# A change to a kernel

A Trainium2 kernel in raw Bass. Each change is traced through the code before it is run; then its result is given, and at the end why.

## The inputs

From the reference program:

~~~python
D_MODEL = 1024
BATCH = 1
SEQ = 256
DEPTH = 2
N_A_LAYERS = DEPTH // 2
N_B_LAYERS = DEPTH - N_A_LAYERS
D_FF = 2816
FFN_HALF = 0.5
SSM_EXPAND = 2
SSM_D_INNER = SSM_EXPAND * D_MODEL
SSM_HEAD_DIM = 64
SSM_HEADS = SSM_D_INNER // SSM_HEAD_DIM
SSM_GROUPS = 4
SSM_STATE = 128
SSM_CONV = 4
SSM_CHUNK = 256
SSM_CONV_DIM = SSM_D_INNER + 2 * SSM_GROUPS * SSM_STATE
SSM_IN_DIM = SSM_D_INNER + SSM_CONV_DIM + SSM_HEADS
ATT_HEAD_DIM = 64
ATT_HEADS = D_MODEL // ATT_HEAD_DIM
ATT_KV_HEADS = ATT_HEADS // 8
ATT_GROUP = ATT_HEADS // ATT_KV_HEADS
ATT_WINDOW = 128
ATT_BLOCK = ATT_WINDOW
REL_BUCKETS = 32
REL_MAX_DIST = ATT_WINDOW
EPS = 1e-6
DEPTH_2 = 1
CHUNK = 64
MLA_HEADS = 8
MLA_Q_RANK = 384
MLA_KV_RANK = 256
MLA_NOPE = 64
MLA_ROPE = 32
MLA_V = 64
MLA_QK = MLA_NOPE + MLA_ROPE
ROPE_THETA = 10000.0
Q_BLOCK = 128
RWKV_HEADS = 8
RWKV_HEAD = 64
RWKV_DIM = RWKV_HEADS * RWKV_HEAD
W_LORA = 64
A_LORA = 64
G_LORA = 128
LN_X_EPS = 64e-5
IN_COLS = MLA_COLS + RWKV_COLS
def setup_inputs(seed=0):
    out = dict(first_inputs(seed))
    for name, value in second_inputs(seed + 1).items():
        if name != "x":
            out[name + "_2"] = value
    return out
def setup_inputs(seed=0):
    import zlib
    import numpy as np
    out = dict(_drawn_inputs(seed))
    spreads = {}
    factors = {'ssm_conv_b': 3.432,
     'kv_norm': 2.757,
     'k_norm': 4.32,
     'attn_norm': 4.977,
     'q_norm': 4.944,
     'sinks': 4.679,
     'g_mix_2': 3.111,
     'g_cq_2': 6.339,
     'g_ckv_2': 3.778,
     'g_qnorm_2': 6.551,
     'g_knorm_2': 5.996,
     'g_attn_out_2': 29.693,
     'w2_2': 3.633,
     'a0_2': 4.321,
     'k_k_2': 25.031,
     'k_a_2': 3.288,
     'ln_x_w_2': 53.821,
     'ln_x_b_2': 56.321,
     'g_ffn_2': 23.89}
    for name, (base, spread) in spreads.items():
        noise = np.random.default_rng([zlib.crc32(name.encode()), seed]).standard_normal(out[name].shape)
        drawn = base * np.exp(spread * noise) if base else spread * noise
        out[name] = __import__('jax').numpy.asarray(drawn.astype(out[name].dtype))
    for name, factor in factors.items():
        out[name] = (out[name] * factor).astype(out[name].dtype)
    return out
~~~

## The kernel

This version passes the check below. Parts that the changes do not touch are left out, as marked.

~~~python
import math
from contextlib import ExitStack
import numpy as np
import concourse.bass as bass
from concourse import mybir
F32 = mybir.dt.float32
F32R = mybir.dt.float32r
BF16 = mybir.dt.bfloat16
I32 = mybir.dt.int32
U32 = mybir.dt.uint32
ALU = mybir.AluOpType
ACT = mybir.ActivationFunctionType
AX = mybir.AxisListType
P = 128
T = 256
TT = T // P
D = 1024
# ... lines 18 to 22 left out
GROUPS = 4
GHEADS = 8
HD = 64
GI = GHEADS * HD
CONV = 4
# ... lines 28 to 41 left out
    at, out = 0, {}
# ... lines 43 to 56 left out
        at, n = CONSTS[name]
# ... lines 58 to 75 left out
    for n, lo in ((16, 1), (32, 16), (64, 32)):
# ... lines 77 to 115 left out
KEPT = 56
AWAY = NKEYS - KEPT
ROUTE_PRE = 3 * PH
PRE = ROUTE_PRE + 8
CHUNK = 16
NCHUNKS = T // CHUNK
# ... lines 122 to 131 stand in the diff
    "attn_out": (2, [1, 1, 1, 1]),
    "rwkv": (1, [4, 4, 3, 3]),
    "mla": (1, [1, 1, 2, 2]),
    "mla_heads": (2, [1, 1, 0, 0]),
    "mix_out": (2, [1, 1, 1, 1]),
    "route": (PH, [1, 1, 2, 1]),
    "gate_u": ((PRE - ROUTE_PRE) // 2, [1, 0, 1, 0]),
    "peer_v": (PRE // 2, [0, 1, 0, 1]),
    "peer_b": ((NKEYS - PRE) // 2, [1, 1, 1, 1]),
}
SPLIT_STAGES = ("ffn0", "ffn1", "ffn2", "ffn3", "ssm", "rwkv", "peer")
PLAIN_STAGES = ("kv", "attn", "peer")
# ... lines 144 to 154 stand in the diff
    norm_no = {s: n for n, s in enumerate([s for s in stages if s not in ("mla", "mix")])}
    sums = [s for s in stages if s not in ("kv", "rwkv", "mla")]
    upd = {s: len([x for x in stages[:stages.index(s)] if x in sums]) for s in stages}
    ffn_no = {s: n for n, s in enumerate([s for s in stages if s.startswith("ffn")])}
    split_norms = {norm_no[s]: len([x for x in SPLIT_STAGES if x in stages and norm_no[x] < norm_no[s]]) for s in norm_no}
    ring_order = [r for s in stages for r in RING_OF.get(s, (s,))]
    def use(stage, slot, i=0, nth=0):
        before = sum(RING_PLAN[r][0] * RING_PLAN[r][1][slot] for r in ring_order[:ring_order.index(stage)])
        return before + nth + i * RING_PLAN[stage][1][slot]
    def use_split(stage, slot, i=0, nth=0):
        order = [r for r in ring_order if r in SPLIT_RINGS]
        before = sum(RING_PLAN[r][0] * RING_PLAN[r][1][slot] for r in order[:order.index(stage)])
# ... lines 167 to 169 left out
    def S(name):
        if name not in sems:
            sems[name] = ctx.enter_context(nc.semaphore(name))
        return sems[name]
    def sb(name, shape, dt=F32):
        return ctx.enter_context(nc.sbuf_tensor(name, shape, dt))
    with ctx:
# ... lines 177 to 184 left out
        x_hi, x_lo = sb("x_hi", [P, 2, T], F32R), sb("x_lo", [P, 2, T], F32R)
        zeros = sb("zeros", [P, 512], BF16)
        stat = sb("stat", [P, 16])
        credit = sb("credit", [P, 1])
        arena = sb("arena", [P, 28064])
        bank = [ctx.enter_context(nc.psum_tensor(f"bank{i}", [P, 512], F32)) for i in range(8)]
        ACC = bank[0:4]
        UP = bank[4:6]
        TP = bank[6:8]
        ROT = bank[4:8]
        def C(name, a=0, b=None):
            at, n = CONSTS[name]
            return con[:, at + a:at + (n if b is None else b)]
        def V(name, a=0, b=None):
            at, n = VECS[name]
            return vec[:, at + a:at + (n if b is None else b)]
        def VD(name, start, n=1):
            return vec[:, bass.ds(VECS[name][0] + start, n)]
        def area(at, *shape):
            n = int(np.prod(shape))
            a = arena[:, at:at + n]
            if len(shape) == 2:
                a = a.rearrange("p (a b) -> p a b", a=shape[0])
            if len(shape) == 3:
                a = a.rearrange("p (a b c) -> p a b c", a=shape[0], b=shape[1])
            return a
        def spread(col, n):
            return col.unsqueeze(2).broadcast_to([col.shape[0], col.shape[1], n])
# ... lines 213 to 216 left out
        def load(sp, slot, src, stage, i=0, nth=0):
            sp.wait_ge(freed[slot], use(stage, slot, i, nth) + 1)
            sp.dma_start(ring[slot][:, 0:src.shape[-1]], src).then_inc(full[slot], 16)
        def arrived(pe, slot, stage, i=0, nth=0):
            pe.wait_ge(full[slot], (use(stage, slot, i, nth) + 1) * 16)
        def multiplied(eng, slot, stage, i=0, nth=0):
            eng.wait_ge(freed[slot], use(stage, slot, i, nth) + 2)
        def make_hi(act, slot, stage, i, nth=0):
            act.wait_ge(full[slot], (use(stage, slot, i, nth) + 1) * 16)
            act.wait_ge(split_read[slot], use_split(stage, slot, i, nth) + 1)
            act.activation(w_hi[slot][:, :], ring[slot][:, :], ACT.Copy).then_inc(hi_made[slot], 1)
        def make_lo(dve, slot, stage, i, nth=0):
            dve.wait_ge(hi_made[slot], use_split(stage, slot, i, nth) + 1)
            dve.tensor_tensor(w_lo[slot][:, :], ring[slot][:, :], w_hi[slot][:, :].bitcast(F32),
                              ALU.subtract).then_inc(freed[slot], 1)
# ... lines 232 to 237 left out
        def lead_next(dve, before):
            for stage in stages[stages.index(before) + 1:][:1]:
                lead_vector(dve, stage, slice(0, 1))
        def project_first(pe, stage, *products, one_bank=False):
# ... lines 242 to 250 left out
            for out, slot, ring_stage, i, nth in products:
                for c in range(DC):
                    if c % 4 == 0:
                        u_split_ready(pe, stage, 2 + c // 2)
                    mm = pe.matmul(out, w_hi[slot][:, c * P:(c + 1) * P], u_lo[:, c, :], start=False, stop=c == DC - 1,
                                   skip_group_check=True)
                mm.then_inc(split_read[slot], 1)
        def split_done(eng, slot, stage, i, nth=0):
            eng.wait_ge(split_read[slot], use_split(stage, slot, i, nth) + 2)
        def passes(pe, out, left, right, start, stop):
            for n, (a, b) in enumerate(((0, 0), (0, 1), (1, 0))):
                mm = pe.matmul(out, left[a], right[b], start=start and n == 0, stop=stop and n == 2,
                               skip_group_check=True)
            return mm
        def project_split(pe, out, slot, stage, i, nth=0):
            multiplied(pe, slot, stage, i, nth)
            for c in range(DC):
                cols = slice(c * P, (c + 1) * P)
                mm = passes(pe, out, (w_hi[slot][:, cols], w_lo[slot][:, cols]), (u_hi[:, c, :], u_lo[:, c, :]),
                            c == 0, c == DC - 1)
            return mm.then_inc(split_read[slot], 1)
        def close_split(pe, b, slot, stage, i, last=False):
            multiplied(pe, slot, stage, i)
            for q in range(4):
                rows, cols = slice((q // 2) * P, (q // 2 + 1) * P), slice((q % 2) * 512, (q % 2 + 1) * 512)
                mm = passes(pe, ACC[q][:, :], (x_hi[:, b, rows], x_lo[:, b, rows]),
                            (w_hi[slot][:, cols], w_lo[slot][:, cols]), False, last)
                if last and q < 3:
                    mm.then_inc(S("acc_done"), 1)
            return mm.then_inc(split_read[slot], 1)
        def project(pe, out, slot, width=P):
# ... lines 282 to 285 left out
        def close_into(pe, left, right, last=False):
# ... lines 287 to 291 left out
        def clear_acc(pe, updates):
            pe.wait_ge(S("h_updated"), 4 * updates + 1)
            for q in range(4):
                pe.matmul(ACC[q][:, :], zeros[:, 0:P], zeros[:, :], start=True, stop=False,
                          skip_group_check=True)
        def out_sync(sp, stage, weight):
            with sp.Fori(0, RING_PLAN[stage][0]) as i:
                for n in range(4):
                    load(sp, n, weight[bass.ds(4 * i + n, 1), :, :], stage, i)
        def left_no(stage, i, n):
            order = [r for r in ring_order if r in OUT_RINGS]
            return sum(4 * RING_PLAN[r][0] for r in order[:order.index(stage)]) + 4 * i + n
        def out_tensor(pe, stage, updates):
            bodies = RING_PLAN[stage][0]
            def body(i, last):
                for n in range(4):
                    pe.wait_ge(S("left_ready"), left_no(stage, i, n) + 1)
                    close_split(pe, n % 2, n, stage, i, last and n == 3)
# ... lines 310 to 313 left out
        def out_scalar(act, stage, src):
            with act.Fori(0, RING_PLAN[stage][0]) as i:
                for n in range(4):
                    make_hi(act, n, stage, i)
                    before = (n + 2) % 4
                    act.wait_ge(split_read[before], use_split(stage, before, i) + (1 if n < 2 else 2))
                    act.activation(x_hi[:, n % 2:n % 2 + 1, :], src[:, bass.ds(4 * i + n, 1), :],
                                   ACT.Copy).then_inc(S("left_hi"), 1)
        def out_vector(dve, stage, src):
# ... lines 323 to 331 left out
        def rstd(act, out, src, n, eps):
            act.activation(out, src, ACT.Ln, scale=1.0 / n, bias=eps)
            act.drain()
            return act.activation(out, out, ACT.Exp, scale=-0.5)
# ... lines 336 to 342 left out
        def norm_scalar(act, s):
# ... lines 344 to 346 left out
            for q in range(4):
                tt = q // 2
# ... lines 349 to 352 left out
                if q % 2 == 0:
                    act.activation(stat[:, 4 + tt:5 + tt], stat[:, q:q + 1], ACT.Identity, scale=1.0 / D,
                                   bias=stat[:, 14:15])
                else:
                    act.activation(stat[:, 8 + tt:9 + tt], stat[:, q:q + 1], ACT.Ln, scale=1.0 / D,
                                   bias=stat[:, 4 + tt:5 + tt])
                    act.drain()
                    act.activation(stat[:, 10 + tt:11 + tt], stat[:, 8 + tt:9 + tt], ACT.Exp,
                                   scale=-0.5).then_inc(S("norm_root"), 1)
            to = u_t if s in PLAIN_STAGES else u_hi
            for q in (1, 3):
                act.wait_ge(S("norm_turned"), 4 * m + q + 1)
                for c in range(4):
                    ins = act.activation(quarter(to, q)[:, c, :], TURNED[q][:, c * P:(c + 1) * P], ACT.Identity,
                                         scale=V(GAIN[s], 4 + c, 5 + c))
                ins.then_inc(S("u_turned"), 1)
            if split and s in PLAIN_STAGES:
                act.wait_ge(S("u_made"), 2 * m + 2)
                for q in range(4):
                    if q % 2:
                        act.wait_ge(S("u_turned"), 2 * m + q // 2 + 1)
                    act.activation(quarter(u_hi, q), quarter(u_t, q), ACT.Copy).then_inc(S("u_t_split"), 1)
        def norm_vector(dve, s):
            m, split = norm_no[s], s in SPLIT_STAGES
            gain = GAIN[s]
            def rows(tt):
                dve.wait_ge(S("norm_root"), 2 * m + tt + 1)
# ... lines 380 to 382 left out
            def turned(q, to):
                dve.wait_ge(S("norm_turned"), 4 * m + q + 1)
                dve.tensor_tensor(quarter(to, q), TURNED[q][:, :].rearrange("p (c t) -> p c t", c=4),
                                  spread(V(gain, 0, 4), P), ALU.mult).then_inc(S("u_made"), 1)
            def lo(q):
                if q % 2:
                    dve.wait_ge(S("u_turned"), 2 * m + q // 2 + 1)
                for c in range(4):
                    ins = dve.scalar_tensor_tensor(quarter(u_lo, q)[:, c, :], TURNED[q][:, c * P:(c + 1) * P],
                                                   V(gain, 4 * (q % 2) + c, 4 * (q % 2) + c + 1),
                                                   quarter(u_hi, q)[:, c, :].bitcast(F32), ALU.mult, ALU.subtract)
                ins.then_inc(S("u_split"), 1)
            rows(0)
            if s in PLAIN_STAGES:
# ... lines 397 to 399 left out
                for q in range(4) if split else ():
                    dve.wait_ge(S("u_t_split"), q + 1)
                    dve.tensor_tensor(quarter(u_lo, q), quarter(u_t, q), quarter(u_hi, q).bitcast(F32),
                                      ALU.subtract).then_inc(S("u_split"), 1)
# ... lines 404 to 413 left out
        def norm_tensor(pe, s):
# ... lines 415 to 417 left out
            for q in range(4):
# ... lines 419 to 421 left out
                for c in range(4):
                    at = (q % 2) * 512 + c * P
                    mm = pe.transpose(TURNED[q][:, c * P:(c + 1) * P], norm_u[:, q // 2, at:at + P], C("ident"))
                mm.then_inc(S("norm_turned"), 1)
            if s in PLAIN_STAGES:
                u_t_ready(pe, s)
        def u_t_ready(eng, s):
            eng.wait_ge(S("u_made"), 2 * norm_no[s] + 2)
# ... lines 430 to 441 stand in the diff
        silu_buf = area(4 * D, 2, T)
        hid_buf = area(4 * D + 2 * T, 2, T)
        def ffn_tile(kind, k, i, b):
            return (2 + b, f"ffn{k}", i, 0) if kind == 2 else (kind, f"ffn{k}", i, b)
        def ffn_next(k, i, b):
            return (0, i + 1, b), (1, i + 1, b), (2, i + b, 1 - b)
        def ffn_sync(sp, k):
            def tile(kind, i, b):
                load(sp, ffn_tile(kind, k, i, b)[0], io[("w1", "w3", "w2")[kind]][k, bass.ds(2 * i + b, 1), :, :],
                     *ffn_tile(kind, k, i, b)[1:])
# ... lines 452 to 479 left out
        def ffn_scalar(act, k):
            def silu(b, i):
                split_done(act, *ffn_tile(1, k, i, b))
                act.activation(silu_buf[:, b, :], UP[b][:, 0:T], ACT.Silu).then_inc(S("silu_ready"), 1)
# ... lines 484 to 494 left out
        def ffn_vector(dve, k):
            stage = f"ffn{k}"
            base = FC * ffn_no[stage]
            def gate(b, i):
# ... lines 499 to 503 left out
                dve.tensor_tensor(x_lo[:, b, :], hid_buf[:, b, :], x_hi[:, b, :].bitcast(F32),
                                  ALU.subtract).then_inc(S("hid_ready"), 1)
            for kind in range(2):
                make_lo(dve, *ffn_tile(kind, k, 0, 1))
            with dve.Fori(0, FC // 2 - 1) as i:
                for b in range(2):
                    gate(b, i)
                    for kind, *at in ffn_next(k, i, b):
                        make_lo(dve, *ffn_tile(kind, k, *at))
            gate(0, FC // 2 - 1)
            make_lo(dve, *ffn_tile(2, k, FC // 2 - 1, 1))
            gate(1, FC // 2 - 1)
            lead_next(dve, stage)
            update_h(dve, 0.5, upd[stage], stage)
        GAIN = {"ffn0": "g_ffn0", "ssm": "g_ssm", "ffn1": "g_ffn1", "kv": "g_kv", "ffn2": "g_ffn2", "attn": "g_attn",
# ... lines 519 to 525 stand in the diff
        decay = area(9664, GHEADS, 384)
        y_grp = area(12736, 4, T)
        y_sq = area(13760, 4, T)
        y_all = area(0, 4 * GROUPS, T)
        y_root = area(15808, T)
        acum_all = area(16384, 4 * GHEADS, T)
        dt_work = area(24576, 5, T)
# ... lines 533 to 689 stand in the diff
            dve.drain()
            dve.tensor_scalar(dt_work[H32, 0, :], dt_work[H32, 2, :], stat[H32, 6:7], -1.0, ALU.mult, ALU.mult)
# ... lines 692 to 771 stand in the diff
        v_all = area(6224, 4, P)
        k_sq = area(6736, 2, T)
        k_root = area(7248, 2, T)
        rel = area(7760, 16)
        bias_line = area(7776, 384)
        bias_all = area(8192, 16, 384)
        line_dram = nc.dram_tensor("line_dram", (16, 384), F32, kind="Internal").ap()
        bias_dram = nc.dram_tensor("bias_dram", (16, P * 384), F32, kind="Internal").ap()
        def kv_sync(sp):
            for n in range(3):
                load(sp, n, io["w_kv"][n, :, :], "kv")
            sp.wait_ge(S("h_updated"), 4 * upd["kv"] + 1)
            sp.dma_start(rel[0:BUCKETS, :], io["rel_bias"]).then_inc(S("rel_loaded"), 16)
        def kv_pool(pool):
# ... lines 786 to 788 left out
            pool.dma_start(bias_all[:, :, :], line_dram.unsqueeze(0).broadcast_to([P, 16, 384])).then_inc(S("line_moved"), 16)
            pool.wait_ge(S("line_moved"), 32)
            pool.dma_start(bias_dram.rearrange("h (p y) -> p h y", p=P), bias_all[:, :, :]).then_inc(S("bias_stored"), 16)
        def kv_tensor(pe):
            for n in range(2):
                arrived(pe, n, "kv")
                project(pe, ROT[n][:, 0:T], n).then_inc(freed[n], 1)
# ... lines 796 to 808 left out
        def kv_scalar(act):
            for n in range(2):
                multiplied(act, n, "kv")
                act.activation(k_sq[:, n, :], ROT[n][:, 0:T], ACT.Square).then_inc(S("qk_squared"), 1)
            act.wait_ge(S("qk_summed"), 1)
            rstd(act, k_root, ROT[3][:, :].rearrange("p (a b) -> p a b", a=2), HD, stat[:, 14:15]).then_inc(S("qk_rooted"), 1)
        def kv_vector(dve):
            dve.wait_ge(S("line_done"), 1)
            dve.tensor_tensor(bias_line[0:16, :], ACC[0][0:16, 0:384], C("outside")[0:16, :],
                              ALU.add).then_inc(S("line_ready"), 1)
# ... lines 819 to 841 left out
        def attn_sync(sp):
# ... lines 843 to 846 left out
            def table(b, i):
                sp.wait_ge(S("scored"), 4 * i + 2 * b + 2)
                for a in range(2):
                    rows = bias_dram[bass.ds(4 * i + 2 * b + a, 1), 127:127 + P * 383].rearrange(
# ... lines 851 to 867 left out
        def attn_tensor(pe):
# ... lines 869 to 876 left out
            def scores(b, i):
# ... lines 878 to 928 left out
            out_tensor(pe, "attn_out", upd["attn"])
# ... lines 930 to 1028 left out
        SYNC["attn"], TENSOR["attn"], SCALAR["attn"], VECTOR["attn"] = attn_sync, attn_tensor, attn_scalar, attn_vector
# ... lines 1030 to 1036 left out
        a_gate, g_gate = area(17544, 4, T), area(18568, 4, T)
# ... lines 1038 to 1079 left out
            def tile(k):
                pe.wait_ge(S("rw_evicted"), k + 1)
                project_split(pe, bank[k % 4][:, 0:T], *in_place(k))
# ... lines 1083 to 1633 left out
            def scores(i):
                for a in range(2):
                    pe.wait_ge(S("mqk_ready"), 2 * i + a + 1)
                    q, k = qk_rope[Q_, a, 0:T], qk_rope[Q_, a, T:512]
                    out = group(i)[a]
                    pe.matmul(out[:, 0:P], q[:, 0:P], k[:, 0:P], start=True, stop=True)
                    pe.matmul(out[:, P:384], q[:, P:T], k, start=True, stop=True).then_inc(S("m_scores"), 1)
# ... lines 1641 to 1754 left out
        SYNC["mla"], TENSOR["mla"], SCALAR["mla"], VECTOR["mla"] = mla_sync, mla_tensor, mla_scalar, mla_vector
# ... lines 1756 to 1759 left out
            out_tensor(pe, "mix_out", upd["mix"])
# ... lines 1761 to 1765 left out
        SYNC["mix"], TENSOR["mix"], SCALAR["mix"], VECTOR["mix"] = mix_sync, mix_tensor, mix_scalar, mix_vector
# ... lines 1767 to 1802 left out
            def ahead(n, i):
                load(sp, 2 * n, io["expert_u"][bass.ds(ROUTE_PRE + 2 * i + n, 1), :, :], "gate_u", i)
# ... lines 1805 to 2180 left out
    conv_w, conv_b = x["ssm_conv_w"][0], x["ssm_conv_b"][0]
# ... lines 2182 to 2220 left out
        "ssm_in": group_tiles, "ssm_dt": tiles(np.concatenate([w_in[:, 5120:5152], np.zeros((D, P - 32), np.float32)], 1))[0],
# ... lines 2222 to 2241 left out
    io = {k[3:]: nc.dram_tensor(k, a.shape, mybir.dt.from_np(a.dtype), kind="ExternalInput").ap()
          for k, a in arrays.items()}
# ... lines 2244 to 2247 left out
~~~

## The check

Each version is built for the chip and then run in the instruction-level simulator with its race detector on. The run must end, and the outputs must be finite and agree with the reference within bounds. A version can fail by a data race, a semaphore race, a deadlock, NaN or inf, wrong values, a read of memory that it has not written, or a refusal by the build. The simulator fills memory that was never written with NaN and refuses most reads of bytes that still belong to an earlier tile.

## Change 1, to the kernel above

~~~diff
--- before.py
+++ after.py
@@ -122,10 +122,7 @@
 GROUP = 8
 RING_PLAN = {
     **{f"ffn{k}": (FC // 2, [2, 2, 1, 1]) for k in range(4)},
-    "dt": (1, [0, 0, 1, 0]),
-    "ssm_first": (1, [2, 2, 1, 1]),
-    "ssm": (GROUPS - 1, [3, 3, 2, 2]),
-    "ssm_last": (1, [1, 1, 1, 1]),
+    "ssm": (1, [11, 10, 10, 10]),
     "ssm_out": (GROUPS, [1, 1, 1, 1]),
     "kv": (1, [1, 1, 1, 0]),
     "attn": (4, [1, 1, 0, 0]),
@@ -144,11 +141,11 @@
 LOG_AND_EXP = "natural_log_exp_and_others"
 OUT_RINGS = ("ssm_out", "attn_out", "mix_out")
 FIRST_CONSTS = 4 * P
-SPLIT_RINGS = SPLIT_STAGES + ("dt", "ssm_first", "ssm_last", "mla", "peer_v", "peer_b") + OUT_RINGS
-RING_OF = {"ssm": ("dt", "ssm_first", "ssm", "ssm_last", "ssm_out"), "attn": ("attn", "attn_out"), "mla": ("mla", "mla_heads"), "mix": ("mix_out",),
+SPLIT_RINGS = SPLIT_STAGES + ("mla", "peer_v", "peer_b") + OUT_RINGS
+RING_OF = {"ssm": ("ssm", "ssm_out"), "attn": ("attn", "attn_out"), "mla": ("mla", "mla_heads"), "mix": ("mix_out",),
            "peer": ("route", "gate_u", "peer_v", "peer_b")}
 LEAD = {**{f"ffn{k}": [(0, f"ffn{k}"), (1, f"ffn{k}"), (2, f"ffn{k}")] for k in range(4)},
-        "ssm": [(0, "ssm_first"), (1, "ssm_first"), (2, "dt")],
+        "ssm": [(n, "ssm") for n in range(4)],
         "rwkv": [(n, "rwkv") for n in range(4)]}
 STAGES = ["ffn0", "ssm", "ffn1", "kv", "ffn2", "attn", "ffn3", "rwkv", "mla", "mix", "peer"]
 def program(nc, io, stages=STAGES):
@@ -430,12 +427,12 @@
             eng.wait_ge(S("u_turned"), 2 * norm_no[s] + 2)
         def u_split_ready(eng, stage, quarters=4):
             eng.wait_ge(S("u_split"), 4 * split_norms[norm_no[stage]] + quarters)
-        def update_h(dve, scale, updates, ring_stage):
+        def update_h(dve, scale, updates, ring_stage, last_slot=3):
             for q in range(4):
                 if q < 3:
                     dve.wait_ge(S("acc_done"), 3 * updates + q + 1)
                 else:
-                    split_done(dve, 3, ring_stage, RING_PLAN[ring_stage][0] - 1)
+                    split_done(dve, last_slot, ring_stage, RING_PLAN[ring_stage][0] - 1)
                 part = half_of(h, q)
                 dve.scalar_tensor_tensor(part, ACC[q][:, :], scale, part, ALU.mult,
                                          ALU.add).then_inc(S("h_updated"), 1)
@@ -519,7 +516,7 @@
                 "ffn3": "g_ffn3", "rwkv": "g_mix", "peer": "g_peer"}
         SYNC, POOL, SCALAR, VECTOR, TENSOR = {}, {}, {}, {}, {}
         x_pad = area(4096, 6, 260)
-        conv = area(5696, 6, T)
+        convs = [area(at, 6, T) for at in (5696, 25984)]
         z_act = area(7232, 4, T)
         xdt = area(8256, TT, GI)
         cb = area(9280, 384)
@@ -533,157 +530,254 @@
         dt_cols = area(25856, 4, 32)
         acum_dram = nc.dram_tensor("acum_dram", (32, T), F32, kind="Internal").ap()
         H32 = slice(0, 32)
+        SSM_TILES = 10 * GROUPS + 1
+        DT = 1
+        def ssm_no(G, m):
+            return 0 if (G, m) == (0, 0) else 10 * G + 1 + m
+        def ssm_place(s):
+            if s < SSM_TILES:
+                return s % 4, "ssm", 0, s // 4
+            return s % 4, "ssm_out", (s - SSM_TILES) // 4, 0
         def ssm_sync(sp):
-            for n in range(2):
-                load(sp, n, io["ssm_in"][0, n, :, :], "ssm_first")
-            load(sp, 2, io["ssm_dt"], "dt")
-            for n in (3, 2, 4, 5):
-                load(sp, n % 4, io["ssm_in"][0, n, :, :], "ssm_first", 0, n // 4)
-            with sp.Fori(0, GROUPS - 1) as i:
-                for n in range(10):
-                    src = io["ssm_in"][bass.ds(i, 1), 6 + n, :, :] if n < 4 else io["ssm_in"][bass.ds(i + 1, 1), n - 4, :, :]
-                    load(sp, n % 4, src, "ssm", i, n // 4)
-            for n in range(4):
-                load(sp, n, io["ssm_in"][GROUPS - 1, 6 + n, :, :], "ssm_last")
-            out_sync(sp, "ssm_out", io["ssm_out"])
+            for s in range(SSM_TILES):
+                G, m = (s - 1) // 10, (s - 1) % 10
+                src = io["ssm_dt"] if s == DT else io["ssm_in"][G, m, :, :] if s else io["ssm_in"][0, 0, :, :]
+                slot, stage, i, nth = ssm_place(s)
+                load(sp, slot, src, stage, i, nth)
+            for b in range(4 * GROUPS):
+                slot, stage, i, nth = ssm_place(SSM_TILES + b)
+                load(sp, slot, io["ssm_out"][b, :, :], stage, i, nth)
         def ssm_pool(pool):
+            def spread_rows(at, n):
+                pool.dma_start(acum_all[:, at:at + n, :], acum_dram[at:at + n, :].unsqueeze(0).broadcast_to([P, n, T])).then_inc(
+                    S("acum_spread"), 16)
             pool.wait_ge(S("acum_ready"), 1)
             pool.dma_start(acum_dram, dt_work[H32, 4, :]).then_inc(S("acum_stored"), 16)
             pool.wait_ge(S("acum_stored"), 16)
-            for i in range(GROUPS):
-                if i:
-                    pool.wait_ge(S("decay_ready"), 2 * i - 1)
-                rows = slice(GHEADS * i, GHEADS * (i + 1))
-                pool.dma_start(acum_all[:, rows, :], acum_dram[rows, :].unsqueeze(0).broadcast_to([P, GHEADS, T])).then_inc(
-                    S("acum_spread"), 16)
-        def place(n, i):
-            if isinstance(i, int) and i < 0:
-                return (n - 4) % 4, "ssm_first", 0, (n - 4) // 4
-            return n % 4, "ssm", i, n // 4
-        def next_place(n, i):
-            if isinstance(i, int) and i < 0:
-                return place(n + 4, i) if n < 6 else place((2, 3, 0, 1)[n - 6], 0)
-            return place(n + 4, i) if n < 6 else place((2, 3, 0, 1)[n - 6], i + 1)
+            spread_rows(0, GHEADS)
+            for G in range(1, GROUPS):
+                for part in range(4):
+                    pool.wait_ge(S("ssm_evicted"), ssm_no(G - 1, 6 if G == 1 else 2 * part) + (part if G == 1 else 0) + 5)
+                    spread_rows(GHEADS * G + 2 * part, 2)
+        def spread_by(G):
+            return 16 if G == 0 else 16 * (4 * G + 1)
         def ssm_tensor(pe):
-            pe.wait_ge(S("ssm_evicted"), 1)
-            project_first(pe, "ssm", (bank[0][:, 0:T], *place(4, -1)), (UP[0][:, 0:T], 2, "dt", 0, 0))
-            def project_place(n, i):
-                pe.wait_ge(S("ssm_evicted"), 10 * i + 6 + n + (3 if n < 2 else 1))
-                slot, stage, body, nth = place(n, i)
-                project_split(pe, bank[slot][:, 0:T], slot, stage, body, nth)
-            for n in range(5, 10):
-                project_place(n, -1)
+            def tile(s):
+                pe.wait_ge(S("ssm_evicted"), s + 1)
+                project_split(pe, bank[s % 4][:, 0:T], *ssm_place(s))
+            def turn_x(G):
+                pe.wait_ge(S("y_normed"), G + 1)
+                pe.wait_ge(S("conv_act"), 6 * G + 6)
+                for tt in range(TT):
+                    for k in range(4):
+                        mm = pe.transpose(TP[tt][:, k * P:(k + 1) * P], convs[G % 2][:, 2 + k, tt * P:(tt + 1) * P], C("ident"))
+                    mm.then_inc(S("x_turned"), 1)
+            def state_products(G):
+                conv = convs[G % 2]
+                pe.matmul(UP[1][:, 0:T], conv[:, 0, 0:P], conv[:, 1, :], start=True, stop=True)
+                pe.matmul(UP[1][:, T:384], conv[:, 0, P:T], conv[:, 1, P:T], start=True,
+                          stop=True).then_inc(S("cb_done"), 1)
+            def outputs(G):
+                pe.wait_ge(S("xdt_ready"), 2 * G + 2)
+                for r in range(GHEADS):
+                    pe.wait_ge(S("scores_ready"), 2 * G + r // 4 + 1)
+                    k, a = r // 2, (r % 2) * HD
+                    out = UP[k // 2][a:a + HD, (k % 2) * T:(k % 2 + 1) * T]
+                    pe.matmul(out, xdt[:, 0, r * HD:(r + 1) * HD], decay[:, r, 0:T], start=True, stop=False,
+                              skip_group_check=True)
+                    mm = pe.matmul(out[:, P:T], xdt[:, 1, r * HD:(r + 1) * HD], decay[:, r, T:384], start=False,
+                                   stop=True, skip_group_check=True)
+                    if r % 4 == 3:
+                        mm.then_inc(S("y_done"), 1)
+            def square_sums(G):
+                pe.wait_ge(S("y_squared"), G + 1)
+                for k in range(4):
+                    mm = pe.matmul(TP[0][:, 0:T], C("ones"), y_sq[:, k, :], start=(k == 0), stop=(k == 3))
+                mm.then_inc(S("y_summed"), 1)
+            def close(b):
+                pe.wait_ge(S("left_ready"), left_no("ssm_out", 0, b) + 1)
+                slot, stage, i, nth = ssm_place(SSM_TILES + b)
+                close_split(pe, b % 2, slot, stage, i, b == 4 * GROUPS - 1)
+            project_first(pe, "ssm", (bank[0][:, 0:T], *ssm_place(0)), (bank[1][:, 0:T], *ssm_place(DT)))
+            for s in range(2, 5):
+                tile(s)
             pe.wait_ge(S("acum_ready"), 1)
             for n in range(4):
                 src = dt_work[H32, 4 if n < 2 else 2, (n % 2) * P:(n % 2 + 1) * P]
                 mm = pe.transpose(TP[0][:, n * 32:(n + 1) * 32], src, C("ident", 0, 32)[H32, :])
             mm.then_inc(S("dt_turned"), 1)
+            for s in range(5, 11):
+                tile(s)
             pe.wait_ge(S("dt_cols_ready"), 1)
-            def body(i, more=True):
-                def ahead(*places):
-                    for n in places if more else ():
-                        project_place(n, i)
-                for n in range(4):
-                    project_place(n, i)
-                pe.wait_ge(S("y_normed"), i + 1)
-                pe.wait_ge(S("conv_act"), 6 * i + 6)
-                for tt in range(TT):
-                    for k in range(4):
-                        mm = pe.transpose(TP[tt][:, k * P:(k + 1) * P], conv[:, 2 + k, tt * P:(tt + 1) * P], C("ident"))
-                    mm.then_inc(S("x_turned"), 1)
-                ahead(4, 5)
-                pe.wait_ge(S("xdt_ready"), 2 * i + 1)
-                pe.matmul(TP[0][:, 0:T], conv[:, 0, 0:P], conv[:, 1, :], start=True, stop=True)
-                pe.matmul(TP[0][:, T:384], conv[:, 0, P:T], conv[:, 1, P:T], start=True,
-                          stop=True).then_inc(S("cb_done"), 1)
-                ahead(6, 7)
-                pe.wait_ge(S("xdt_ready"), 2 * i + 2)
-                for r in range(GHEADS):
-                    pe.wait_ge(S("scores_ready"), 2 * i + r // 4 + 1)
-                    k, a = r // 2, (r % 2) * HD
-                    out = ROT[k][a:a + HD, 0:T]
-                    pe.matmul(out, xdt[:, 0, r * HD:(r + 1) * HD], decay[:, r, 0:T], start=True, stop=False,
-                              skip_group_check=True)
-                    mm = pe.matmul(out[:, P:T], xdt[:, 1, r * HD:(r + 1) * HD], decay[:, r, T:384], start=False,
-                                   stop=True, skip_group_check=True)
-                    if r % 2:
-                        mm.then_inc(S("y_done"), 1)
-                ahead(8)
-                pe.wait_ge(S("y_squared"), i + 1)
-                for k in range(4):
-                    mm = pe.matmul(TP[1][:, 0:T], C("ones"), y_sq[:, k, :], start=(k == 0), stop=(k == 3))
-                mm.then_inc(S("y_summed"), 1)
-                ahead(9)
-            with pe.Fori(0, GROUPS - 1) as i:
-                body(i)
-            body(GROUPS - 1, more=False)
-            out_tensor(pe, "ssm_out", upd["ssm"])
+            for G in range(GROUPS - 1):
+                turn_x(G)
+                state_products(G)
+                for m in range(4):
+                    tile(ssm_no(G + 1, m))
+                outputs(G)
+                tile(ssm_no(G + 1, 4))
+                tile(ssm_no(G + 1, 5))
+                square_sums(G)
+                for m in range(6, 10):
+                    tile(ssm_no(G + 1, m))
+            turn_x(GROUPS - 1)
+            state_products(GROUPS - 1)
+            pe.wait_ge(S("ssm_evicted"), SSM_TILES + 4)
+            clear_acc(pe, upd["ssm"])
+            for b in range(4):
+                close(b)
+            outputs(GROUPS - 1)
+            close(4)
+            close(5)
+            square_sums(GROUPS - 1)
+            for b in range(6, 4 * GROUPS):
+                close(b)
         def ssm_scalar(act):
-            make_hi(act, *place(7, -1))
-            make_hi(act, *place(6, -1))
-            act.wait_ge(S("dt_raw"), 1)
-            act.activation(dt_work[H32, 1, :], dt_work[H32, 0, :], ACT.Abs)
+            def evict(G, m):
+                s = ssm_no(G, m)
+                split_done(act, *ssm_place(s))
+                src = bank[s % 4][:, 0:T]
+                if m < 6:
+                    act.activation(x_pad[:, m, CONV - 1:CONV - 1 + T], src, ACT.Copy)
+                    col = (6 * G + m) * CONV + CONV - 1
+                    act.activation(convs[G % 2][:, m, :], src, ACT.Identity, scale=V("conv_w", col, col + 1),
+                                   bias=V("conv_b", 6 * G + m, 6 * G + m + 1)).then_inc(S("ssm_evicted"), 1)
+                else:
+                    if G:
+                        act.wait_ge(S("y_gated"), G)
+                    act.activation(z_act[:, m - 6, :], src, ACT.Silu).then_inc(S("ssm_evicted"), 1)
+                make_hi(act, *ssm_place(s + 4))
+            def conv_silu(G, *tiles_of):
+                for m in tiles_of:
+                    act.wait_ge(S("conv_done"), 6 * G + m + 1)
+                    act.activation(convs[G % 2][:, m, :], convs[G % 2][:, m, :], ACT.Silu).then_inc(S("conv_act"), 1)
+            def gates_of_group(G):
+                act.preload_act_table(ACT.Silu)
+                conv_silu(G, 0, 1, 2, 3)
+                for m in range(6, 9):
+                    evict(G, m)
+                conv_silu(G, 4, 5)
+                evict(G, 9)
+            def decay_exps(G):
+                act.preload_act_table_set(LOG_AND_EXP)
+                for b in range(2):
+                    act.wait_ge(S("decay_ready"), 2 * G + b + 1)
+                    part = decay[:, 4 * b:4 * b + 4, :]
+                    act.activation(part, part, ACT.Exp).then_inc(S("decay_exp"), 1)
+            def squares(G):
+                act.wait_ge(S("y_gated"), G + 1)
+                act.activation(y_sq[:, :, :], y_grp[:, :, :], ACT.Square).then_inc(S("y_squared"), 1)
+            def roots(G):
+                act.wait_ge(S("y_summed"), G + 1)
+                rstd(act, y_root, TP[0][:, 0:T], GI, stat[:, 14:15]).then_inc(S("y_rooted"), 1)
+            def left_hi(b):
+                act.wait_ge(S("y_normed"), b // 4 + 2)
+                if b >= 2:
+                    slot, stage, i, nth = ssm_place(SSM_TILES + b - 2)
+                    split_done(act, slot, stage, i, nth)
+                act.activation(x_hi[:, b % 2, :], y_all[:, b, :], ACT.Copy).then_inc(S("left_hi"), 1)
+                if 2 <= b < 4 * GROUPS - 2:
+                    make_hi(act, *ssm_place(SSM_TILES + b + 2))
+            evict(0, 0)
+            split_done(act, *ssm_place(DT))
+            act.activation(dt_work[H32, 0, :], bank[1][H32, 0:T], ACT.Identity,
+                           bias=V("dt_bias")[H32, :]).then_inc(S("ssm_evicted"), 1)
+            act.drain()
+            act.activation(dt_work[H32, 1, :], dt_work[H32, 0, :], ACT.Abs).then_inc(S("dt_raw"), 1)
             act.drain()
             act.activation(dt_work[H32, 1, :], dt_work[H32, 1, :], ACT.Exp, scale=-1.0)
             act.activation(stat[H32, 6:7], V("a_log")[H32, :], ACT.Exp)
             act.drain()
             act.activation(dt_work[H32, 1, :], dt_work[H32, 1, :], ACT.Ln, bias=C("ones", 0, 1)[H32, :]).then_inc(S("dt_log"), 1)
-            def evict(n, i, more=True):
-                slot, stage, body, nth = place(n, i)
-                split_done(act, slot, stage, body, nth)
-                src = bank[slot][:, 0:T]
-                if n < 4:
-                    act.activation(z_act[:, n, :], src, ACT.Silu).then_inc(S("ssm_evicted"), 1)
-                else:
-                    act.activation(x_pad[:, n - 4, CONV - 1:CONV - 1 + T], src, ACT.Copy).then_inc(S("ssm_evicted"), 1)
-                if more:
-                    make_hi(act, *next_place(n, i))
-            def conv_silu(i, *tiles_of):
-                for n in tiles_of:
-                    act.wait_ge(S("conv_done"), 6 * i + n + 1)
-                    act.activation(conv[:, n, :], conv[:, n, :], ACT.Silu).then_inc(S("conv_act"), 1)
-            def body(i, more=True):
-                def ahead(*places):
-                    for n in places if more else ():
-                        evict(n, i)
-                act.preload_act_table(ACT.Silu)
-                evict(0, i, more)
-                evict(1, i, more)
-                conv_silu(i, 0, 1)
-                evict(2, i, more)
-                evict(3, i, more)
-                conv_silu(i, 2, 3, 4, 5)
-                act.preload_act_table_set(LOG_AND_EXP)
+            make_hi(act, *ssm_place(DT + 4))
+            for m in range(1, 6):
+                evict(0, m)
+            gates_of_group(0)
+            for G in range(GROUPS - 1):
+                decay_exps(G)
+                for m in range(4):
+                    evict(G + 1, m)
+                squares(G)
+                evict(G + 1, 4)
+                evict(G + 1, 5)
+                roots(G)
+                gates_of_group(G + 1)
+            decay_exps(GROUPS - 1)
+            for b in range(6):
+                left_hi(b)
+            squares(GROUPS - 1)
+            left_hi(6)
+            left_hi(7)
+            roots(GROUPS - 1)
+            for b in range(8, 4 * GROUPS):
+                left_hi(b)
+        def ssm_vector(dve):
+            def lo(s):
+                make_lo(dve, *ssm_place(s))
+            def decays(G):
+                dve.wait_ge(S("acum_spread"), spread_by(G))
+                for r in range(GHEADS):
+                    head = GHEADS * G + r
+                    for tt in range(TT):
+                        last = dve.tensor_scalar(decay[:, r, 0:T] if tt == 0 else decay[:, r, T:384],
+                                                 acum_all[:, head, tt * P:T], dt_cols[:, tt, head:head + 1], 0.0,
+                                                 ALU.subtract, ALU.min)
+                    if r % 4 == 3:
+                        last.then_inc(S("decay_ready"), 1)
+            def convolve(G, *tiles_of):
+                conv = convs[G % 2]
+                for tap in range(CONV - 1):
+                    for m in tiles_of:
+                        col = (6 * G + m) * CONV + tap
+                        if tap == 0:
+                            dve.wait_ge(S("ssm_evicted"), ssm_no(G, m) + 5)
+                        ins = dve.scalar_tensor_tensor(conv[:, m, :], x_pad[:, m, tap:tap + T], V("conv_w", col, col + 1),
+                                                       conv[:, m, :], ALU.mult, ALU.add)
+                        if tap == CONV - 2:
+                            ins.then_inc(S("conv_done"), 1)
+                    dve.drain()
+            def times_dt(G):
+                for tt in range(TT):
+                    dve.wait_ge(S("x_turned"), 2 * G + tt + 1)
+                    dt_of = dt_cols[:, 2 + tt, GHEADS * G:GHEADS * (G + 1)]
+                    dve.tensor_tensor(xdt[:, tt, :].rearrange("p (r q) -> p r q", r=GHEADS),
+                                      TP[tt][:, :].rearrange("p (r q) -> p r q", r=GHEADS),
+                                      spread(dt_of, HD), ALU.mult).then_inc(S("xdt_ready"), 1)
+            def causal_products(G):
+                dve.wait_ge(S("cb_done"), G + 1)
+                dve.tensor_tensor(cb[:, :], UP[1][:, 0:384], C("causal"), ALU.mult)
+                dve.drain()
+            def scores(G):
                 for b in range(2):
-                    act.wait_ge(S("decay_ready"), 2 * i + b + 1)
+                    dve.wait_ge(S("decay_exp"), 2 * G + b + 1)
                     part = decay[:, 4 * b:4 * b + 4, :]
-                    act.activation(part, part, ACT.Exp).then_inc(S("decay_exp"), 1)
-                ahead(4, 5, 6, 7)
-                act.wait_ge(S("y_gated"), i + 1)
-                act.activation(y_sq[:, :, :], y_grp[:, :, :], ACT.Square).then_inc(S("y_squared"), 1)
-                ahead(8)
-                act.wait_ge(S("y_summed"), i + 1)
-                rstd(act, y_root, TP[1][:, 0:T], GI, stat[:, 14:15]).then_inc(S("y_rooted"), 1)
-                ahead(9)
-            for n in range(4, 10):
-                evict(n, -1)
-            with act.Fori(0, GROUPS - 1) as i:
-                body(i)
-            body(GROUPS - 1, more=False)
-            act.wait_ge(S("y_normed"), GROUPS + 1)
-            out_scalar(act, "ssm_out", y_all)
-        def ssm_vector(dve):
+                    dve.tensor_tensor(part, part, cb.unsqueeze(1).broadcast_to([P, 4, 384]),
+                                      ALU.mult).then_inc(S("scores_ready"), 1)
+            def gated_outputs(G):
+                for k in range(4):
+                    dve.wait_ge(S("y_done"), 2 * G + k // 2 + 1)
+                    dve.scalar_tensor_tensor(y_grp[:, k, :], convs[G % 2][:, 2 + k, :], V("d_skip", 4 * G + k, 4 * G + k + 1),
+                                             UP[k // 2][:, (k % 2) * T:(k % 2 + 1) * T], ALU.mult, ALU.add)
+                dve.drain()
+                dve.wait_ge(S("ssm_evicted"), ssm_no(G, 9) + 5)
+                dve.tensor_tensor(y_grp[:, :, :], y_grp[:, :, :], z_act[:, :, :], ALU.mult).then_inc(S("y_gated"), 1)
+            def normed(G):
+                dve.wait_ge(S("y_rooted"), G + 1)
+                for k in range(4):
+                    at = 4 * G + k
+                    ins = dve.scalar_tensor_tensor(y_all[:, at, :], y_grp[:, k, :], V("g_gate", at, at + 1), y_root, ALU.mult,
+                                                   ALU.mult)
+                ins.then_inc(S("y_normed"), 1)
+            def left_lo(b):
+                dve.wait_ge(S("left_hi"), left_no("ssm_out", 0, b) + 1)
+                dve.tensor_tensor(x_lo[:, b % 2, :], y_all[:, b, :], x_hi[:, b % 2, :].bitcast(F32),
+                                  ALU.subtract).then_inc(S("left_ready"), 1)
             dve.wait_ge(S("rest_loaded"), 16)
             dve.memset(x_pad[:, :, 0:CONV - 1], 0.0)
             dve.memset(dt_work[H32, 3, :], 1.0)
-            dve.drain()
-            make_lo(dve, *place(7, -1))
-            split_done(dve, 2, "dt", 0)
-            dve.tensor_scalar(dt_work[H32, 0, :], UP[0][H32, 0:T], V("dt_bias")[H32, :], None,
-                              ALU.add).then_inc(S("dt_raw"), 1)
-            dve.drain()
+            lo(4)
+            dve.wait_ge(S("dt_raw"), 1)
             dve.tensor_scalar(dt_work[H32, 2, :], dt_work[H32, 0, :], 0.0, None, ALU.max)
-            make_lo(dve, *place(6, -1))
             dve.wait_ge(S("dt_log"), 1)
             dve.drain()
             dve.tensor_tensor(dt_work[H32, 2, :], dt_work[H32, 2, :], dt_work[H32, 1, :], ALU.add)
@@ -692,80 +786,63 @@
             dve.drain()
             dve.tensor_tensor_scan(dt_work[H32, 4, :], dt_work[H32, 3, :], dt_work[H32, 0, :], 0.0, ALU.mult,
                                    ALU.add).then_inc(S("acum_ready"), 1)
-            for n in range(4, 10):
-                make_lo(dve, *next_place(n, -1))
+            lo(5)
+            lo(6)
+            convolve(0, 0, 1)
+            lo(7)
             dve.wait_ge(S("dt_turned"), 1)
             dve.tensor_copy(dt_cols[:, :, :], TP[0][:, 0:P].rearrange("p (a b) -> p a b", a=4)).then_inc(S("dt_cols_ready"), 1)
-            dve.drain()
-            def decays(i):
-                for r in range(GHEADS):
-                    row = acum_all[:, bass.ds(GHEADS * i + r, 1), :]
-                    for tt in range(TT):
-                        last = dve.tensor_scalar(decay[:, r:r + 1, 0:T] if tt == 0 else decay[:, r:r + 1, T:384],
-                                                 row if tt == 0 else acum_all[:, bass.ds(GHEADS * i + r, 1), P:T],
-                                                 dt_cols[:, tt, bass.ds(GHEADS * i + r, 1)], 0.0,
-                                                 ALU.subtract, ALU.min)
-                    if r % 4 == 3:
-                        last.then_inc(S("decay_ready"), 1)
-            def convolve(i, tiles_of):
-                for tap in range(CONV):
-                    for n in tiles_of:
-                        col = (i * 6 + n) * CONV + tap
-                        if tap == 0:
-                            dve.wait_ge(S("ssm_evicted"), 10 * i + n + 5)
-                            dve.tensor_scalar(conv[:, n, :], x_pad[:, n, 0:T], VD("conv_w", col),
-                                              VD("conv_b", i * 6 + n), ALU.mult, ALU.add)
-                        else:
-                            ins = dve.scalar_tensor_tensor(conv[:, n, :], x_pad[:, n, tap:tap + T],
-                                                           VD("conv_w", col), conv[:, n, :], ALU.mult, ALU.add)
-                            if tap == CONV - 1:
-                                ins.then_inc(S("conv_done"), 1)
-                    dve.drain()
-            def body(i, more=True):
-                def lo_after(*places):
-                    for n in places if more else ():
-                        make_lo(dve, *next_place(n, i))
-                convolve(i, range(2, 6))
-                lo_after(0, 1, 2)
-                dve.wait_ge(S("acum_spread"), 16 * (i + 1))
-                decays(i)
-                lo_after(3)
-                for tt in range(TT):
-                    dve.wait_ge(S("x_turned"), 2 * i + tt + 1)
-                    dt_of = dt_cols[:, 2 + tt, bass.ds(GHEADS * i, GHEADS)]
-                    dve.tensor_tensor(xdt[:, tt, :].rearrange("p (r q) -> p r q", r=GHEADS),
-                                      TP[tt][:, :].rearrange("p (r q) -> p r q", r=GHEADS),
-                                      spread(dt_of, HD), ALU.mult).then_inc(S("xdt_ready"), 1)
-                dve.wait_ge(S("cb_done"), i + 1)
-                dve.tensor_tensor(cb[:, :], TP[0][:, 0:384], C("causal"), ALU.mult)
-                dve.drain()
-                for b in range(2):
-                    dve.wait_ge(S("decay_exp"), 2 * i + b + 1)
-                    part = decay[:, 4 * b:4 * b + 4, :]
-                    dve.tensor_tensor(part, part, cb.unsqueeze(1).broadcast_to([P, 4, 384]),
-                                      ALU.mult).then_inc(S("scores_ready"), 1)
-                lo_after(4, 5)
-                for k in range(4):
-                    dve.wait_ge(S("y_done"), 4 * i + k + 1)
-                    dve.scalar_tensor_tensor(y_grp[:, k, :], conv[:, 2 + k, :], VD("d_skip", 4 * i + k),
-                                             ROT[k][:, 0:T], ALU.mult, ALU.add)
-                dve.drain()
-                dve.wait_ge(S("ssm_evicted"), 10 * i + 14)
-                dve.tensor_tensor(y_grp[:, :, :], y_grp[:, :, :], z_act[:, :, :], ALU.mult).then_inc(S("y_gated"), 1)
-                lo_after(6, 7, 8)
-                if more:
-                    convolve(i + 1, range(0, 2))
-                dve.wait_ge(S("y_rooted"), i + 1)
-                for k in range(4):
-                    ins = dve.scalar_tensor_tensor(y_all[:, bass.ds(4 * i + k, 1), :], y_grp[:, k:k + 1, :],
-                                                   VD("g_gate", 4 * i + k), y_root.unsqueeze(1), ALU.mult, ALU.mult)
-                ins.then_inc(S("y_normed"), 1)
-                lo_after(9)
-            convolve(0, range(0, 2))
-            with dve.Fori(0, GROUPS - 1) as i:
-                body(i)
-            body(GROUPS - 1, more=False)
-            out_vector(dve, "ssm_out", y_all)
+            lo(8)
+            convolve(0, 2, 3)
+            lo(9)
+            lo(10)
+            decays(0)
+            lo(11)
+            convolve(0, 4, 5)
+            lo(12)
+            for G in range(GROUPS - 1):
+                s = ssm_no(G + 1, 0)
+                lo(s + 2)
+                times_dt(G)
+                causal_products(G)
+                lo(s + 3)
+                scores(G)
+                lo(s + 4)
+                lo(s + 5)
+                convolve(G + 1, 0, 1)
+                lo(s + 6)
+                lo(s + 7)
+                gated_outputs(G)
+                convolve(G + 1, 2, 3)
+                lo(s + 8)
+                decays(G + 1)
+                lo(s + 9)
+                normed(G)
+                convolve(G + 1, 4, 5)
+                lo(s + 10)
+                lo(s + 11)
+            G, s = GROUPS - 1, SSM_TILES
+            lo(s + 2)
+            times_dt(G)
+            causal_products(G)
+            left_lo(0)
+            left_lo(1)
+            lo(s + 3)
+            scores(G)
+            for b in range(2, 5):
+                left_lo(b)
+                lo(s + b + 2)
+            gated_outputs(G)
+            for b in range(5, 8):
+                left_lo(b)
+                lo(s + b + 2)
+            normed(G)
+            for b in range(8, 4 * GROUPS):
+                left_lo(b)
+                if b < 4 * GROUPS - 2:
+                    lo(s + b + 2)
+            lead_next(dve, "ssm")
+            update_h(dve, 1.0, upd["ssm"], "ssm_out", last_slot=(s + 4 * GROUPS - 1) % 4)
         POOL["ssm"] = ssm_pool
         SYNC["ssm"], TENSOR["ssm"], SCALAR["ssm"], VECTOR["ssm"] = ssm_sync, ssm_tensor, ssm_scalar, ssm_vector
         k_all = area(5200, 4, T)
~~~

### Trace

1. The hunks in order.
 - RING_PLAN: four ssm rings become one, `"ssm": (1, [11, 10, 10, 10])`.
 - SPLIT_RINGS, RING_OF, LEAD: the leads become slots 0..3.
 - `update_h` gains `last_slot`.
 - `convs`: a second conv buffer at arena 25984.
 - ssm_sync and ssm_place: a flat tile number s. ssm_pool: split spreads on `acum_spread`.
 - ssm_tensor: banks 0..3 for tiles, UP[1] for cb, UP[0..1] for y, TP[0] for sums.
 - ssm_scalar: the dt bias, last conv tap and bias, left halves.
 - ssm_vector: three taps, static loops, left_lo, the ending.

2. Ring counts. Tiles s = 0..40 give slot 0 the eleven values 0, 4..40 and the others ten each, which agrees with the plan. ssm_out tiles 41..56 use slots 1, 2, 3, 0 with i = (s-41)//4, so tile 44 is slot 0, i = 0, and tile 56 is slot 0, i = 3. Each slot is used once per i. `last_slot=(s + 4 * GROUPS - 1) % 4` = 56 % 4 = 0. Closed.

3. Sources. s = 0 loads tile (0,0), s = 1 loads dt, s = 2 loads (0,1), s = 11 loads (1,0), s = 40 loads (3,9). `ssm_no` gives the same numbers. Evictions happen in s order, so after tile s the count is s + 5, with four credits whose origin is not printed. `tile(4)` waits for 5, the eviction of tile 0. The removed wait for 1 is covered for `tile(2)`, which waits for 3: tiles 0 and 1 alone can add only 2.

4. Arena. convs[1] spans 25984..27520; dt_cols ends at 25984 and the arena at 28064. Group 2 rewrites convs[0] only after ACT passed `y_summed` and `y_gated` of group 0, so the PE and DVE reads are over. x_pad tile m is rewritten after all six `conv_done` of the previous group. Closed for the printed names.

5. Convolution. ACT writes conv = w3 * x + b; DVE adds taps 0, 1, 2 with a drain between taps. x_pad columns 3..258 hold x and columns 0..2 the memset zeros. The sum is the old one. ACT now reads `V("conv_w")`, `V("dt_bias")` and `C("ones")` with no printed order after `rest_loaded`. Which columns that DMA fills is in lines left out, so nothing is concluded.

6. PSUM. cb goes to UP[1] and is read by `causal_products` before `scores_ready`, so `outputs` overwrites it in order. In UP[0], heads 0 and 2 share quadrants, and the start of head 2 clears bits only after head 0's two matmuls are complete. `y_done` comes at r = 3 and r = 7, so DVE reads UP[0] while PE writes UP[1]. TP[0] sums follow `xdt_ready` 2G+2. `clear_acc` follows ssm_evicted 45, all 41 tiles out of banks 0..3. Closed.

7. Deadlock. `lo(s)` needs `make_hi(s)`, which follows the eviction of s-4. For G = 0: lo(13) needs eviction 9, lo(14) needs 10, lo(15) needs 11, and tile 11 needs only lo(11) and eviction 7. `gated_outputs(0)` needs tiles 11..14 issued, with lo(14) done. `normed(0)` needs tile 16, with lo(16) done. In the last group, close(0) needs lo(41), made at the end of G = 2; left_hi(2) needs close(0); DVE's lo(45) follows. close(3) needs left_ready 4, met before `gated_outputs(3)`. left_hi(12) needs y_normed 5, met by normed(3). No cycle. The lead on slot 0 for ffn1 waits for close(15), which does not need update_h. Closed.

8. acum_spread. Old gate: `pool.wait_ge(S("decay_ready"), 2 * i - 1)`. DVE raises it only after its wait for 16*i, so spread i was never in flight before the earlier wait had been met. New gate for G = 1, parts 0..3: ssm_evicted 7+5+part = 12, 13, 14, 15, the evictions of (0,6)..(0,9). Is DVE past `dve.wait_ge(S("acum_spread"), 16)` by then? Evicting (0,6) needs conv_silu 0..3, hence convolve(0,2,3), and tile 7, hence lo(7). DVE's order is convolve(0,2,3), lo(9), lo(10), decays(0). Nothing makes eviction 7 wait for decays(0). Evictions (0,7) and (0,8) need lo(8) and lo(9), also earlier. Only (0,9) follows conv_silu(4,5) and so decays(0).

9. Does Pool itself wait for the first spread before issuing the second? After `acum_stored` there is no wait on acum_spread. The Trainium skill's DMA page says a DMA's 16 engines post their increments independently, two DMAs in flight sharing one semaphore can satisfy a wait before the first has landed, and queue position does not order completion. So the value 16 can be made of increments from spread 0 and from G = 1 part 0.

10. Middle trip. For G = 2, part 0 waits for 11+5 = 16, the eviction of (1,0); part 1 for 18, part 2 for 20. DVE's wait before decays(1) is 16*5 = 80, after convolve(1,2,3). Part 0 needs only tile 11 evicted, which lo(15) already required, so it is certainly permitted before that wait. Up to five DMAs are then in flight and 80 can include part 0 of G = 2 in place of a missing share of G = 1. The same holds for G = 3 parts against the wait for 144. Only the last wait, 208, asks for every increment.

11. Could the destination be harmless? decays(1) reads acum_all rows 8..15, just what the late share would write, so a satisfied wait does not prove its data. The first symptom is the wait itself, ambiguous between increments. In a typical timing the earlier spread lands long before, so values may be right and only the detector objects. The parts of one group sharing the semaphore are not the fault, since their own wait asks for the total.

12. Weighing. Ring counts, banks, buffers and the cross-engine order close. The one open fault is `acum_spread`, first at the wait for 16 and again at 80 and 144: increments of a later spread are not ordered with an earlier wait. An unordered read of acum_all is the data side of the same thing. The forecast is a semaphore race, with a pass possible if the check treats one queue's DMAs as completing in order.

Verdict before the run: it fails with a semaphore race (chance of passing: 38 in 100).

### Result

The version failed with a semaphore race.

~~~text
SemaphoreRace: Pool (I-1004) increments semaphore 150:acum_spread from 16 to 32 and is not ordered after DVE (I-3417)'s wait for it >= 16, which can be met by Pool (I-1002) (incremented it to 16) and also by this update: on hardware the wait may pass after either.
~~~

## Trying a fix

Step 9 found it. Likely Pool I-1002 is `spread_rows(0, GHEADS)`, Pool I-1004 is part 0 of G = 1, and DVE I-3417 is the wait for 16 before `decays(0)`. Pool must await each group's total before spreading the next, which also closes step 10's waits for 80 and 144.

~~~diff
--- before.py
+++ after.py
@@ -557,4 +557,5 @@
             spread_rows(0, GHEADS)
             for G in range(1, GROUPS):
+                pool.wait_ge(S("acum_spread"), spread_by(G - 1))
                 for part in range(4):
                     pool.wait_ge(S("ssm_evicted"), ssm_no(G - 1, 6 if G == 1 else 2 * part) + (part if G == 1 else 0) + 5)
~~~

Pool now waits for 16, 80 and 144 before groups 1, 2 and 3, so every later increment follows those that DVE's earlier wait counted. The final 208 counts all thirteen DMAs. Each new wait depends only on DMAs already issued, so it adds no cycle. The main remaining risk is a hidden fault, such as ACT's reads of `V("conv_w")` and `V("dt_bias")` without a printed wait on `rest_loaded`. Chance of passing: 80 in 100.

The patched version passed the check.

The run confirms that the three added waits clear the race and cause no deadlock in the simulator; no chip ran the patched version. It cures the fault: each group's first spread now follows the earlier total. It gives up the overlap between transfers of different groups and keeps that between the four parts of one. "Pool must await each group's total" is too strong: ordering the next spread after DVE's wait would also do.

## Why change 1 failed

An increment that a wait did not count is safe when it is ordered after that wait, or after the increments that the wait counted. The message applies this rule, and the Trainium skill's DMA page gives the mechanism behind it.

Before the change, `pool.wait_ge(S("decay_ready"), 2 * i - 1)` supplied the first of these orders.

By that page a chip could be harmed: `decays(0)` could read rows of `acum_all` that have not landed. Not run.

The trace in hindsight. The forecast of the trace was right, by the true cause. Steps 8 and 9 decided it.

Step 10, "Up to five DMAs are then in flight", is too low. The G = 2 parts wait for 16, 18, 20 and 22, and evictions 11, 13, 15 and 17 can all precede `decays(1)`. With the four G = 1 parts that permits eight, or nine with spread 0.

Step 7, "tile 11 needs only lo(11) and eviction 7", is false: `turn_x(0)` stands before it on PE and waits for `conv_act` 6, though no cycle follows.

Step 7's ffn1 lead rested on left-out lines, and step 11's "typical timing" was a guess. The patched version settles the deadlock question of step 7 and the doubt of step 5, for the simulator only.

To carry over. When several DMAs count on one semaphore and a change replaces the gate before a later one, check that the later DMA still follows either the consumer's wait for the earlier total or the increments which that wait counts, not merely some other progress of the kernel.
